# A change to a kernel

A Trainium2 kernel in raw Bass. Each change is traced through the code before it is run; then its result is given, and at the end why.

## The inputs

From the reference program:

~~~python
D_MODEL = 1024
BATCH = 1
SEQ = 512
DEPTH = 2
N_MIXERS = 2
N_HGRN_LAYERS = (DEPTH + 1) // 2
N_ATTN_LAYERS = DEPTH // 2
HGRN_EXPAND = 128
HGRN_HEADS = D_MODEL // HGRN_EXPAND
HGRN_KEY_DIM = HGRN_EXPAND
HGRN_VAL_DIM = D_MODEL // HGRN_HEADS
HGRN_QK_WIDTH = HGRN_HEADS * HGRN_KEY_DIM
HGRN_V_WIDTH = HGRN_HEADS * HGRN_VAL_DIM
HGRN_IN_WIDTH = 2 * HGRN_QK_WIDTH + 2 * HGRN_V_WIDTH
HGRN_CHUNK = 64
ATTN_HEAD_DIM = 128
DILATED_GROUPS = ((128, 1), (512, 4), (2048, 16))
HEADS_PER_GROUP = 4
N_GROUPS = len(DILATED_GROUPS)
ATTN_HEADS = HEADS_PER_GROUP * N_GROUPS
ATTN_WIDTH = ATTN_HEADS * ATTN_HEAD_DIM
ROPE_THETA = 10000.0
D_FF = ((8 * D_MODEL // 3 + 255) // 256) * 256
NORM_EPS = 1e-6
DEPTH_2 = 1
NSA_HEADS = 8
NSA_KV_GROUPS = 2
NSA_HPG = NSA_HEADS // NSA_KV_GROUPS
NSA_HEAD_DIM = 64
N_NSA_BRANCH = 3
CMP_LEN = 32
CMP_STRIDE = 16
CMP_HIDDEN = 128
SLC_LEN = 64
SLC_TOPK = 16
WINDOW = 512
Q_BLOCK = 128
FORCE_SCORE = 1.0e4
GLA_HEADS = 4
GLA_DK = 64
def setup_inputs(seed=0):
    out = dict(first_inputs(seed))
    for name, value in second_inputs(seed + 1).items():
        if name != "x":
            out[name + "_2"] = value
    return out
def setup_inputs(seed=0):
    import zlib
    import numpy as np
    out = dict(_drawn_inputs(seed))
    spreads = {}
    factors = {'hgrn_out_norm': 3.049,
     'norm_mix_2': 3.783,
     'cmp_pe_k_2': 8.0,
     'cmp_pe_v_2': 22.821,
     'gla_gate_b_2': 3.461,
     'gla_norm_2': 7.57,
     'norm_ffn_2': 12.243}
    for name, (base, spread) in spreads.items():
        noise = np.random.default_rng([zlib.crc32(name.encode()), seed]).standard_normal(out[name].shape)
        drawn = base * np.exp(spread * noise) if base else spread * noise
        out[name] = jnp.asarray(drawn.astype(out[name].dtype))
    for name, factor in factors.items():
        out[name] = (out[name] * factor).astype(out[name].dtype)
    return out
~~~

## The kernel

This version passes the check below. Parts that the changes do not touch are left out, as marked.

~~~python
import concourse.bass as bass
from concourse import mybir
from contextlib import ExitStack
F32 = mybir.dt.float32
R32 = mybir.dt.float32r
U32 = mybir.dt.uint32
ALU = mybir.AluOpType
ACT = mybir.ActivationFunctionType
AX = mybir.AxisListType
P = 128
T = 512
D = 1024
DC = D // P
# ... lines 14 to 16 left out
HEADS_H = 8
C = 128
NCH = T // C
LEVELS = 7
# ... lines 21 to 34 left out
SLOT = 11 * P
HC = FC // 2
ARENA = 28736
H_AT = ARENA - DC * T
SECTIONS = [
    ("hgrn", 4 * HEADS_H, 8 * P), ("hgrn_out", DC, 8 * P),
# ... lines 41 to 47 left out
WIDTH = {name: width for name, _, width in SECTIONS}
FIRST = {}
_n = 0
for _name, _units, _ in SECTIONS:
    FIRST[_name] = _n
# ... lines 53 to 57 left out
SPLIT = [(name, k) for name, units, _ in SECTIONS for k in range(units) if (name, k) not in PLAIN]
SPLIT_AT = {unit: n for n, unit in enumerate(SPLIT)}
def split_use(section, k, i=None, per=0):
    n = SPLIT_AT[(section, k)]
    done = n + 1 if i is None else i * per + (n + 1)
    if n < 2:
        return n % 2, done, None
    last, lk = SPLIT[n - 2]
    free = FIRST[last] + lk + 1
    return n % 2, done, free if i is None else i * per + free
def two_later(section, k):
    return SPLIT[SPLIT_AT[(section, k)] + 2]
def ring_use(section, k, i=None, per=0):
    n = FIRST[section] + k
    count = 16 * (n // RING + 1)
    return n % RING, count if i is None else i * (16 * per // RING) + count
def program(nc, a, out):
    names = """x_loaded norm_consts consts_loaded w_hi w_lo u_tmp u_hi u_lo_even u_lo_odd g_full g_hi g_lo o_full o_hi o_lo
        m_full m_hi m_lo spilled reloaded nsa_consts w_used h_ready sq_ready sq_sum ms_ready rstd lb_steps
        sig_f sig_q sig_g vf_ready forget key query silu_g log_f cum dec_in dec_out chunk_decay
        x_ready vt_ps vt_ready kt_ps kt_ready score_ps scores st_ps states o_ps o_sq o_ms o_rstd o_scaled
        gate_norm up_norm gate_sig gate_silu stored credit
        av_ready raw_ready rope_cos rope_sin qk_ready sc_ps sc_masked sc_negmax p_exp swapped mix_top mix_diff
        mix_exp mix_mass mix_sum mix_recip mix_weight swapped_back p_norm pt_ps pt_ready ao_ps ao_hi ao_lo
        nt_ready nrot_ps nrope_cos nrope_sin nrope ntm_ready ngate_ready gv_ready cmp_loaded kvpe_zero kvpe
# ... lines 83 to 89 stand in the diff
        s = {n: ctx.enter_context(nc.semaphore(n)) for n in names}
        w_ready = [ctx.enter_context(nc.semaphore(f"w_ready{r}")) for r in range(RING)]
        LINE = 1024
        base = (nc.sbuf_base + 31) // 32 * 32
        arena_at = (base + 511) // 512 * 512
        us_at = (arena_at + 4 * ARENA + LINE - 1) // LINE * LINE
        ctx.enter_context(nc.sbuf_tensor("below", [P, (arena_at - base) // 4], F32))
        arena = sb("arena", ARENA)
        ctx.enter_context(nc.sbuf_tensor("between", [P, (us_at - arena_at) // 4 - ARENA], F32))
        h = arena[:, H_AT:ARENA].rearrange("p (c t) -> p c t", c=DC)
        hid = nc.alloc_sbuf_tensor_at("hid", [P, 2, HC, T], R32, offset=arena_at)
        ao_split = nc.alloc_sbuf_tensor_at("ao_split", [P, 2, GROUPS * HPG, T], R32, offset=arena_at)
        us = ctx.enter_context(nc.sbuf_tensor("u_split", [P, 2, DC, T], R32))
        ws = ctx.enter_context(nc.sbuf_tensor("w_split", [P, 2, 2, SLOT], R32))
        ring = sb("ring", RING, SLOT)
        rs = sb("rs_norm", T)
        gains = sb("gains_sb", NORMS, DC)
        ident = sb("ident_sb", P)
        ones = sb("ones_sb", P)
        lvl_mask = sb("lvl_mask_sb", LEVELS, P // 2)
        reset = sb("reset_sb", T)
        small = sb("small", 16)
        hgain, ggain, eps, waited = [small[:, n:n + 1] for n in range(4)]
# ... lines 113 to 123 left out
        ps = ctx.enter_context(nc.psum_tensor("ps", [P, 8, 512], F32))
        def views(used=0):
            at = [used]
            def take(*shape):
                n = 1
                for x in shape:
                    n *= x
                v = arena[:, at[0]:at[0] + n]
                at[0] += n
                assert at[0] <= ARENA, at[0]
                if len(shape) == 2:
                    v = v.rearrange("p (a b) -> p a b", a=shape[0])
                if len(shape) == 3:
                    v = v.rearrange("p (a b c) -> p a b c", a=shape[0], b=shape[1])
                return v
            return take
        take = views(used=2 * HC * T)
        sq_, sf_, sg_ = take(T), take(T), take(T)
        vf, fg, key0, qry0, lf = take(T), take(T), take(T), take(T), take(T)
        key = [key0, arena[:, 8 * T:9 * T]]
        qry = [qry0, arena[:, 9 * T:10 * T]]
        sgl, bcum = take(T), take(T)
        dec = take(LEVELS + 2, T)
        vT = take(NCH, C)
        kT = take(NCH, C)
        sc_mat = take(T)
        st = take(NCH, P)
        chd = take(NCH)
        osq, ors, otmp = take(T), take(T), take(T)
# ... lines 153 to 158 stand in the diff
        omlb, lb = lbt[:, 6], lbt[:, 5]
        take = views()
        take(GROUPS * HPG, T)
        aV = take(GROUPS, TT * T).rearrange("p g (b n) -> p g b n", b=TT)
        scm = take(4 * T)
        PTs = take(4 * T)
        QK = [take(2 * GROUPS, T) for _ in range(2)]
        raw, tsin = take(2, T), take(2, T)
        own0, stats, e_mix = take(2, TT), take(2, GROUPS, TT), take(GROUPS, TT)
        top, z_sum, z_rec, w0 = [take(TT) for _ in range(4)]
        assert 48 * T + 60 <= H_AT
        SC = [scm[:, 0:1024].rearrange("p (b n) -> p b n", b=4), scm[:, 1024:1536].rearrange("p (b n) -> p b n", b=4),
              scm[:, 1536:2048].rearrange("p (b n) -> p b n", b=4)]
        SC_BANKS = [ps[:, 4:6].rearrange("p a (b n) -> p (a b) n", b=2), ps[:, 6].rearrange("p (b n) -> p b n", b=4),
                    ps[:, 7].rearrange("p (b n) -> p b n", b=4)]
        take = views()
        gdec = take(LEVELS + 2, T)
        gsc, gst, gosq, gors = take(T), take(NCH, P), take(T), take(T)
        gkT = take(3 * P)
        gsig, gsr = take(T), take(2, T)
        la, qg, kg = take(2, T), take(2, T), take(2, T)
        vG = take(TT, HEADS_G * P)
        gchd = take(2, NCH)
        zab, lrS = arena[:, 11 * T:13 * T].rearrange("p (a t) -> p a t", a=2), arena[:, 10 * T:11 * T]
        ngate = take(TT, 3 * HEADS_N)
        hsig, hidk, kc = take(2, 2 * NB), take(2 * NB), take(NB)
        cmx, csum, crec, cw = [take(TT, HEADS_N) for _ in range(4)]
        nmax, nneg, nsum, nrec, nw = [take(2, TT) for _ in range(5)]
        take = views(used=28 * T)
# ... lines 188 to 191 left out
        take = views(used=H_AT)
# ... lines 193 to 198 left out
        shared = arena[:, 0:5120]
# ... lines 200 to 203 left out
        take = views(used=2 * HC * T)
        msig, mtmp = take(4, T), take(2, T)
        assert 2 * HC * T + 6 * T <= 28 * T
        def tokens(g, b):
            return slice(b * P, (b + 1) * P) if g == 0 else slice(b, T, RESIDUES)
# ... lines 209 to 223 left out
        def _(sp):
# ... lines 225 to 228 left out
            for name, units, width in SECTIONS:
                w, n0 = a["w_" + name], FIRST[name]
# ... lines 231 to 238 left out
                if loops > 1:
                    with sp.Fori(0, loops) as i:
                        for k in range(k0, k0 + RING):
                            r = (n0 + k) % RING
                            sp.wait_ge(s["w_used"], i * RING + (n0 + k - RING + 1))
# ... lines 244 to 246 left out
                for k in range(k0, units):
                    r = (n0 + k) % RING
                    sp.wait_ge(s["w_used"], n0 + k - RING + 1)
# ... lines 250 to 269 left out
        def _(pe):
# ... lines 271 to 277 left out
            def unit(section, k, act, bank, i=None, per=0, n=8, ready=None, part=None):
                r, v, _ = split_use(section, k, i, per)
                lo, hi = part or (0, n)
                if lo == 0:
                    pe.wait_ge(s["w_lo"], v)
                for c in range(lo, hi):
                    if ready is not None:
                        ready(c)
                    w = slice(c * P, (c + 1) * P)
                    nc.tensor.matmul(ps[:, bank], ws[:, 0, r, w], act[:, 0, c], start=c == 0, stop=False)
                    nc.tensor.matmul(ps[:, bank], ws[:, 0, r, w], act[:, 1, c], start=False, stop=False)
                    m = nc.tensor.matmul(ps[:, bank], ws[:, 1, r, w], act[:, 0, c], start=False, stop=c == n - 1)
                return m
            THIRDS = ((0, 3), (3, 6), (6, 8))
            def used(m):
                m.then_inc(s["w_used"], 1)
# ... lines 294 to 298 left out
            def u_chunk(m):
                def ready(c):
                    pe.wait_ge(s["u_lo_odd"] if c % 2 else s["u_lo_even"], 4 * m + c // 2 + 1)
                return ready
            def project(section, k_upd, act, sem):
                def chunk(c):
                    pe.wait_ge(sem, c + 1)
                with pe.Fori(0, DC // RING) as i:
                    for j in range(RING):
                        pe.wait_ge(s["h_ready"], i * RING + (8 * k_upd + j + 1))
                        used(unit(section, j, act, j % 2, i, RING, ready=None if j else chunk))
            def ffn(f, k_upd, m):
                for half in range(2):
                    gu, down, G = f"gu{f}{'ab'[half]}", f"down{f}{'ab'[half]}", HC * (2 * f + half)
                    def tile(j, i=None, ready=None):
                        at = G + j + 1 if i is None else i * 2 + (G + j + 1)
                        pe.wait_ge(s["g_full"], at)
                        if ready is not None:
                            pe.wait_ge(s["h_ready"], h_done(k_upd - 1, DC - 2))
                        used(unit(gu, 2 * j, us, 2 * (j % 2), i, 4, ready=ready))
                        if ready is not None:
                            mean_square((1, 3, 6)[f])
                            pe.wait_ge(s["h_ready"], h_done(k_upd - 1, DC - 1))
                        used(unit(gu, 2 * j + 1, us, 2 * (j % 2) + 1, i, 4))
                    tile(0, ready=None if half else u_chunk(m))
# ... lines 324 to 330 left out
                    with pe.Fori(0, DC // 4) as i:
                        for j in range(4):
                            pe.wait_ge(s["h_ready"], i * 4 + (8 * (k_upd + half) + j + 1))
                            used(unit(down, j, hid, 4 + j % 2, i, 4, n=HC, ready=hid_chunk if j == 0 else None))
            BANK = (1, 0, 2, 3)
            FREED = ("sig_f", "query", "silu_g", "vf_ready")
            def hgrn_project(head, k, ready=None, part=None):
                name, first, *loop = hgrn_unit(head, k)
                if head != 0 and (part is None or part[0] == 0):
                    pe.wait_ge(s[FREED[k]], cnt(later(head, -1), 1, 1))
                m = unit(name, first, us, BANK[k], *loop, ready=ready, part=part)
                if part is None or part[1] == 8:
                    used(m)
            def chunk_scores(head, it, dv, k_, q_, rows, first_x=True, between=lambda n: None):
                for c in range(NCH):
                    t = slice(c * C, (c + 1) * C)
                    m = nc.tensor.matmul(ps[:, 4, t], k_[rows, t], q_[rows, t], start=True, stop=True)
                m.then_inc(s["score_ps"], 1)
                for n, levels in enumerate(LEVEL_PAIRS, 1):
# ... lines 350 to 353 left out
                    for k, l in enumerate(levels):
                        for c in range(NCH):
                            t, at = slice(c * C, (c + 1) * C), (k * NCH + c) * C // 2
# ... lines 357 to 359 left out
                    m.then_inc(s["score_ps"], 1)
                    if n < len(LEVEL_PAIRS):
                        between(n - 1)
            def chunk_states(keys, values):
                for c in range(NCH - 1):
                    m = nc.tensor.matmul(ps[:, 6, c * C:(c + 1) * C], keys(c), values(c), start=True, stop=True)
                m.then_inc(s["st_ps"], 1)
            def chunk_outputs(head, it, values, sc, stv, dv, rows):
                pe.wait_ge(s["scores"], cnt(head, 8, 8))
                pe.wait_ge(s["states"], cnt(head, 3, 3))
                pe.wait_ge(s["x_ready"], cnt(it, 9, 9))
                for c in range(NCH):
                    t = slice(c * C, (c + 1) * C)
                    m = nc.tensor.matmul(ps[:, 7, t], values(c), sc[:, t], start=True, stop=c == 0)
                    if c:
                        m = nc.tensor.matmul(ps[:, 7, t], stv[rows, c], dv[rows, L_STATE, t], start=False, stop=True)
                m.then_inc(s["o_ps"], 1)
            def output_mean_square(head, sq):
                pe.wait_ge(s["o_sq"], cnt(head, 1, 1))
                nc.tensor.matmul(ps[:, 6], ones[:], sq, start=True, stop=True).then_inc(s["o_ms"], 1)
            ALL = slice(0, P)
            LAST_HEAD = ((0, 3, 5), (0, 5, 6), (1, 0, 1))
# ... lines 382 to 390 stand in the diff
                pe.wait_ge(s["vf_ready"], cnt(head, 1, 1))
                if not last:
                    pe.wait_ge(s["o_rstd"], cnt(head, 2, 2))
                for c in range(NCH):
                    m = nc.tensor.transpose(ps[:, 3 if last else 6, c * C:(c + 1) * C], vf[:, c * C:(c + 1) * C], ident[:])
                m.then_inc(s["vt_ps"], 1)
                x = (head if isinstance(head, int) else head[1]) % 2
                pe.wait_ge(s["key"], cnt(head, 1, 1))
                pe.wait_ge(s["query"], cnt(head, 1, 1))
                more = not last
                chunk_scores(head, head, dec, key[x], qry[x], ALL,
                             between=lambda n: hgrn_project(nxt, 2, part=THIRDS[n]) if more else hgrn_out(*LAST_HEAD[n]))
                pe.wait_ge(s["vt_ready"], cnt(head, 1, 1))
                if last:
                    pe.wait_ge(s["o_rstd"], 2 * head + 2)
                pe.wait_ge(s["x_ready"], cnt(head, 9, 8))
                for c in range(NCH - 1):
                    m = nc.tensor.transpose(ps[:, 6, c * C:(c + 1) * C], dec[:, L_END, c * C:(c + 1) * C], ident[:])
                m.then_inc(s["kt_ps"], 1)
                if more:
                    hgrn_project(nxt, 3, part=(0, 4))
                else:
                    hgrn_out(0, 6, 7)
                pe.wait_ge(s["kt_ready"], cnt(head, 1, 1))
                chunk_states(lambda c: kT[:, c], lambda c: vT[:, c])
                if more:
                    hgrn_project(nxt, 3, part=(4, 8))
                else:
                    hgrn_out(1, 1, 3)
                chunk_outputs(head, head, lambda c: vT[:, c], sc_mat, st, dec, ALL)
                if not isinstance(head, int):
                    hgrn_project(nxt2, 0)
                elif more:
                    hgrn_out(0, 0, 3)
                else:
                    hgrn_out(1, 3, 5)
                output_mean_square(head, osq)
                if not isinstance(head, int):
                    hgrn_project(nxt2, 1)
                elif last:
                    hgrn_out(1, 5, 7)
            pe.wait_ge(s["norm_consts"], 32)
            mean_square(0)
            for k in range(4):
                hgrn_project(0, k, ready=None if k else u_chunk(0))
            for k in range(2):
# ... lines 437 to 447 stand in the diff
                    w = slice(cc * width, (cc + 1) * width)
                    uh, ul = us[:, 0, c0 + cc, toks], us[:, 1, c0 + cc, toks]
                    nc.tensor.matmul(o, uh, ws[:, 0, rr, w], start=first and cc == 0, stop=False)
                    nc.tensor.matmul(o, uh, ws[:, 1, rr, w], start=False, stop=False)
                    m = nc.tensor.matmul(o, ul, ws[:, 0, rr, w], start=False, stop=last and cc == per - 1)
                return m
            mean_square(2)
            for g in range(GROUPS):
                base = 4 * (g % 2)
                for n in range(4):
                    rr, v, _ = split_use("attn_v", 4 * g + n)
                    pe.wait_ge(s["w_lo"], v)
                    if g == 0:
                        u_chunk(2)(2 * n)
                        u_chunk(2)(2 * n + 1)
                    for tt in range(TT):
                        if g == 2 and n == 0:
                            pe.wait_ge(s["av_ready"], tt + 1)
                        m = by_tokens(ps[:, base + tt], rr, 2, 512, 2 * n, tokens(g, tt), n == 0, n == 3)
                    used(m)
            def qk_tile(N):
                if N >= 4:
# ... lines 470 to 472 left out
                used(unit("attn_qk", N, us, N % 4))
# ... lines 474 to 492 left out
            def attn_out(k):
                n, second = k // 8 * 4 + k % 4, k % 8 // 4
                rr, v, _ = split_use("attn_out", k)
                pe.wait_ge(s["w_lo"], v)
                rows = ps[:, n].rearrange("p (b m) -> p b m", b=TT)
                for c in range(6):
                    g, j, w = c % 3, 2 * second + c // 3, slice(c * P, (c + 1) * P)
                    oh, ol = ao_split[:, 0, g * HPG + j], ao_low(g, j)
                    nc.tensor.matmul(ps[:, n], ws[:, 0, rr, w], oh, start=not second and c == 0, stop=False)
                    nc.tensor.matmul(rows, ws[:, 0, rr, w], ol, start=False, stop=False)
                    m = nc.tensor.matmul(ps[:, n], ws[:, 1, rr, w], oh, start=False, stop=second == 1 and c == 5)
                used(m)
            def attn_core(j):
# ... lines 506 to 512 left out
                for n, g in enumerate((1, 2, 0)):
                    hd = slice(j * P, (j + 1) * P)
# ... lines 515 to 549 left out
            def fm_tile(n):
                if n >= 2:
                    pe.wait_ge(s["nt_ready"], n - 1)
                used(unit("gla_fm", n, us, n % 2, ready=None if n else u_chunk(4)))
            def token_major(section, units, per, width, base, freed=lambda tt: None, after=lambda n: None):
                for n in range(units):
                    rr, v, _ = split_use(section, n)
# ... lines 557 to 562 left out
                    used(m)
# ... lines 564 to 567 left out
            used(unit("gla_lr", 0, us, 0))
# ... lines 569 to 581 left out
            def mid(name, part=None):
                if part is None or part[0] == 0:
                    sem, v = MID_FREED[name]
                    pe.wait_ge(s[sem], v)
                m = unit("mid", MID_UNIT[name], us, MID_BANK[name], part=part)
                if part is None or part[1] == 8:
                    used(m)
# ... lines 589 to 598 left out
            def compress_hidden(x):
                pe.wait_ge(s["kvpe"], 8 * (x + 1))
                pe.wait_ge(s["nrope_sin"], x + 1)
                for half in range(2):
# ... lines 603 to 607 left out
                    used(m)
            def compress_out():
                pe.wait_ge(s["cmp_loaded"], 32)
                pe.wait_ge(s["hid"], 2)
# ... lines 612 to 617 left out
            def compressed_scores():
# ... lines 619 to 622 left out
                for tt in range(TT):
                    for hh in range(HEADS_N):
                        rows = slice(hh // 4 * HD, hh // 4 * HD + HD)
# ... lines 626 to 628 left out
            def gla_scores(hh, weave):
                p, I = hh // 2, HEADS_H + hh
                rows = slice(hh % 2 * HD, hh % 2 * HD + HD)
# ... lines 632 to 634 left out
            def gla_keys(p):
                pe.wait_ge(s["o_rstd"], 2 * (HEADS_H + 2 * p) + 2)
# ... lines 637 to 640 left out
            def gla_states(hh):
                pe.wait_ge(s["kt_ready"], HEADS_H + hh // 2 + 1)
                pe.wait_ge(s["o_rstd"], 2 * (HEADS_H + hh) + 2)
                chunk_states(lambda c: gkT[:, c * P:(c + 1) * P], lambda c: vG[:, c, hh * P:(hh + 1) * P])
            def gla_outputs(hh):
                I = HEADS_H + hh
                rows = slice(hh % 2 * HD, hh % 2 * HD + HD)
                pe.wait_ge(s["o_scaled"], I)
# ... lines 649 to 701 left out
            def nsa_scores(e):
                hh, x = divmod(e, 2)
                rows = slice(hh // 4 * HD, hh // 4 * HD + HD)
# ... lines 705 to 722 left out
            def nsa_values(e):
# ... lines 724 to 727 left out
                vcols = slice(x * P + hh // 4 * HD, x * P + hh // 4 * HD + HD)
                rows = slice(hh % 2 * HD, hh % 2 * HD + HD)
# ... lines 730 to 735 left out
            pe.wait_ge(s["o_scaled"], HEADS_H + HEADS_G)
# ... lines 737 to 746 left out
            for j in range(DC):
                b = 4 * (j % 2)
                pe.wait_ge(s["merged"], j + 1)
                if j == 1:
                    pe.wait_ge(s["oa_acc"], HEADS_N)
                used(unit("merge", 3 * j, us, b))
                used(unit("merge", 3 * j + 1, us, b + 1))
# ... lines 754 to 762 left out
                used(m)
            project("mix_out", 7, hid, s["m_lo"])
# ... lines 765 to 767 left out
        def _(act):
            def hi(section, k, i=None, per=0):
                r, v = ring_use(section, k, i, per)
                slot, _, free = split_use(section, k, i, per)
                w = WIDTH[section]
                if free is not None:
                    act.wait_ge(s["w_used"], free)
                act.wait_ge(w_ready[r], v)
                nc.scalar.copy(ws[:, 0, slot, 0:w], ring[:, r, 0:w]).then_inc(s["w_hi"], 1)
            def norm(n, nxt=None):
                m = NORM_INPUT[n]
                for c in range(DC):
                    if n == 0:
                        act.wait_ge(s["x_loaded"], 16 * 8)
                    else:
                        act.wait_ge(s["h_ready"], h_done(NORM_AFTER[n], c))
# ... lines 784 to 796 left out
            def early_norm(n, section, nxt, weights=lambda c: None):
                m = NORM_INPUT[n]
                for c in range(DC):
# ... lines 800 to 804 left out
                    act.wait_ge(s["h_ready"], h_done(NORM_AFTER[n], c))
# ... lines 806 to 818 left out
            def ffn(f, nxt):
                for half in range(2):
                    gu, down, G = f"gu{f}{'ab'[half]}", f"down{f}{'ab'[half]}", HC * (2 * f + half)
                    def tile(j, i=None):
# ... lines 823 to 833 left out
                        dst = hid[:, 0, j] if i is None else hid[:, 0, bass.ds(i * 2 + j, 1)].rearrange("p a t -> p (a t)")
# ... lines 835 to 846 left out
            def decay_exps(it, dv, part):
                lo, hi, ready = ((5, 7, 2), (3, 5, 4), (0, 3, 7), (7, 8, 8))[part]
                act.wait_ge(s["dec_in"], cnt(it, 8, ready))
# ... lines 850 to 858 left out
            def output_rstd(head, r):
                act.wait_ge(s["o_ms"], cnt(head, 1, 1))
                nc.scalar.activation(r, ps[:, 6], ACT.Ln, scale=1.0 / P, bias=eps[:, 0:1]).then_inc(s["o_rstd"], 1)
                act.wait_ge(s["o_rstd"], cnt(head, 2, 3))
                nc.scalar.activation(r, r, ACT.Exp, scale=-0.5).then_inc(s["o_rstd"], 1)
            act.wait_ge(s["credit"], 2)
            norm(0, "hgrn")
            def hgrn_sigmoid(head, k, dst, done):
                src = (1, 0, 2)[k]
                act.wait_ge(s["w_used"], cnt(head, 4, FIRST["hgrn"] + k + 1))
                if head != 0 and k:
                    act.wait_ge(s[("", "query", "silu_g")[k]], cnt(later(head, -1), 1, 1))
                nc.scalar.activation(dst, ps[:, src], ACT.Sigmoid).then_inc(s[done], 1)
# ... lines 872 to 874 left out
            def hgrn_value(head):
                act.wait_ge(s["w_used"], cnt(head, 4, FIRST["hgrn"] + 4))
# ... lines 877 to 895 left out
            def hgrn_head(head):
# ... lines 897 to 909 left out
                if more:
                    hi(*hgrn_unit(nxt2, 0)) if not isinstance(head, int) else hi("hgrn_out", 0)
# ... lines 912 to 914 left out
                    hi(*hgrn_unit(nxt2, 1)) if not isinstance(head, int) else hi("hgrn_out", 1)
# ... lines 916 to 921 left out
                output_rstd(head, ors)
                act.wait_ge(s["o_full"], cnt(head, 1, 1))
                dst = (hid[:, 0, head] if isinstance(head, int) else
                       hid[:, 0, bass.ds(head[0] * 2 + head[1], 1)].rearrange("p a t -> p (a t)"))
# ... lines 926 to 929 left out
            early_norm(1, "hgrn_out", "gu0a")
            ffn(0, "attn_v")
            norm(2, "attn_v")
            for g in range(GROUPS):
                for k in range(4 * g + 2, 4 * g + 6):
                    hi("attn_v", k) if k < 12 else hi("attn_qk", k - 12)
                for tt in range(TT):
                    act.wait_ge(s["w_used"], FIRST["attn_v"] + 4 * (g + 1))
# ... lines 938 to 940 left out
            def take_raw(N, weights=True):
                if weights:
                    qk_weights(N + 2)
                act.wait_ge(s["w_used"], FIRST["attn_qk"] + N + 1)
# ... lines 945 to 1001 left out
            def take_fm(section, k, bank, dst, scale=1.0):
                act.wait_ge(s["w_used"], FIRST[section] + k + 1)
# ... lines 1004 to 1009 left out
            act.wait_ge(s["w_used"], FIRST["gla_lr"] + 1)
# ... lines 1011 to 1021 left out
            for tt in range(TT):
                act.wait_ge(s["w_used"], FIRST["gla_v"] + 4)
# ... lines 1024 to 1034 left out
            for tt in range(TT):
                act.wait_ge(s["w_used"], FIRST["nsa_tm"] + 2)
# ... lines 1037 to 1043 left out
            def output_gate(n):
                name = f"r{n}"
                ahead("mid", MID_UNIT[name])
                act.wait_ge(s["w_used"], FIRST["mid"] + MID_UNIT[name] + 1)
# ... lines 1048 to 1053 left out
            def hidden_sigmoid(x):
                act.wait_ge(s["w_used"], FIRST["mid"] + MID_UNIT["wv1" if x else "wk1"] + 1)
# ... lines 1056 to 1086 left out
            for g in range(2):
                for k in range(4):
                    rows = slice(32 * k, 32 * k + 32)
# ... lines 1090 to 1125 left out
            for j in range(DC):
                for k in range(2):
                    hi("merge", 3 * (j + 1) + k) if j + 1 < DC else hi("mix_out", k)
                    act.wait_ge(s["w_used"], FIRST["merge"] + 3 * j + k + 1)
# ... lines 1130 to 1134 left out
                nc.scalar.copy(hid[:, 0, j], mtmp[:, j % 2]).then_inc(s["m_hi"], 1)
# ... lines 1136 to 1143 left out
        def _(pool):
            def lo(section, k, i=None, per=0):
                slot, done, _ = split_use(section, k, i, per)
                r, _ = ring_use(section, k)
                w = WIDTH[section]
                pool.wait_ge(s["w_hi"], done)
                nc.gpsimd.tensor_tensor(ws[:, 1, slot, 0:w], ring[:, r, 0:w], ws[:, 0, slot, 0:w].bitcast(F32),
# ... lines 1151 to 1172 left out
            def ffn(f):
                for half in range(2):
                    gu, down, G = f"gu{f}{'ab'[half]}", f"down{f}{'ab'[half]}", HC * (2 * f + half)
                    def tile(j, i=None):
# ... lines 1177 to 1179 left out
                        dst, src = ((hid[:, 1, j], hid[:, 0, j]) if i is None else
                                    [hid[:, x, bass.ds(i * 2 + j, 1)].rearrange("p a t -> p (a t)") for x in (1, 0)])
# ... lines 1182 to 1220 left out
            def hgrn_head(head):
# ... lines 1222 to 1225 left out
                elif head == HEADS_H - 2:
                    hgrn_decayed(nxt, {4: lambda: lo("hgrn_out", 0), 7: lambda: lo("hgrn_out", 1)})
                pool.wait_ge(s["o_hi"], cnt(head, 1, 1))
                dst, src = ((hid[:, 1, head], hid[:, 0, head]) if isinstance(head, int) else
                            [hid[:, x, bass.ds(head[0] * 2 + head[1], 1)].rearrange("p a t -> p (a t)") for x in (1, 0)])
                nc.gpsimd.tensor_tensor(dst, otmp, src.bitcast(F32), ALU.subtract).then_inc(s["o_lo"], 1)
# ... lines 1232 to 1234 left out
            early_norm(1, "hgrn_out", "gu0a")
# ... lines 1236 to 1287 left out
            for j in range(DC):
# ... lines 1289 to 1291 left out
                nc.gpsimd.tensor_tensor(hid[:, 1, j], mtmp[:, j % 2], hid[:, 0, j].bitcast(F32), ALU.subtract
# ... lines 1293 to 1296 left out
        def _(dve):
            def norm(n, done=None):
# ... lines 1299 to 1304 left out
                for c in range(DC):
                    if m is not None and c >= 4:
                        dve.wait_ge(s["u_lo_odd"] if c % 2 else s["u_lo_even"], 4 * m + (c - 4) // 2 + 1)
                    nc.vector.scalar_tensor_tensor(out=h[:, c] if m is None else utmp[:, c % 4], in0=h[:, c],
                                                   scalar=gains[:, n, c:c + 1], in1=rs[:], op0=ALU.mult, op1=ALU.mult
                                                   ).then_inc(done if m is None else s["u_tmp"], 1)
# ... lines 1311 to 1316 left out
            def add_square(n, c):
# ... lines 1318 to 1320 left out
                nc.vector.tensor_tensor(nacc, nsq[:, 0] if c == 1 else nacc, nsq[:, c % 4], ALU.add
                                        ).then_inc(s["sq_sum"], 1)
            def early_input(n, c):
                m = NORM_INPUT[n]
                if c >= 4:
                    dve.wait_ge(s["u_lo_odd"] if c % 2 else s["u_lo_even"], 4 * m + (c - 4) // 2 + 1)
                dve.wait_ge(s["h_ready"], h_done(NORM_AFTER[n], c))
                nc.vector.tensor_scalar(utmp[:, c % 4], h[:, c], gains[:, n, c:c + 1], None, ALU.mult
                                        ).then_inc(s["u_tmp"], 1)
                if c >= 2:
                    add_square(n, c - 1)
                if c % 2:
                    dve.wait_ge(s["u_hi"], 8 * m + c + 1)
                    nc.vector.tensor_tensor(us[:, 1, c], utmp[:, c % 4], us[:, 0, c].bitcast(F32), ALU.subtract
                                            ).then_inc(s["u_lo_odd"], 1)
            def residual_and_input(section, norm):
                for c in range(DC):
                    dve.wait_ge(s["w_used"], FIRST[section] + c + 1)
                    nc.vector.tensor_tensor(h[:, c], h[:, c], ps[:, c % 2], ALU.add).then_inc(s["h_ready"], 1)
                    early_input(norm, c)
            def residual(section, base, norm=None):
                loops = DC if norm is None else DC // 2
                with dve.Fori(0, loops // 2) as i:
                    for j in range(2):
                        dve.wait_ge(s["w_used"], i * 2 + (FIRST[section] + j + 1))
                        hj = h[:, bass.ds(i * 2 + j, 1)].rearrange("p a t -> p (a t)")
                        nc.vector.tensor_tensor(hj, hj, ps[:, base + j], ALU.add).then_inc(s["h_ready"], 1)
                for j in range(loops, DC):
                    dve.wait_ge(s["w_used"], FIRST[section] + j + 1)
                    nc.vector.tensor_tensor(h[:, j], h[:, j], ps[:, base + j % 2], ALU.add).then_inc(s["h_ready"], 1)
                    for c in {5: (1, 2, 3), 6: (4, 5), 7: (6,)}.get(j, ()):
                        add_square(norm, c)
            def ffn(f, norm):
                for half in range(2):
                    gu, down, G = f"gu{f}{'ab'[half]}", f"down{f}{'ab'[half]}", HC * (2 * f + half)
                    def tile(j, i=None, first=False):
# ... lines 1357 to 1360 left out
                        dve.wait_ge(s["w_used"], at(FIRST[gu] + 2 * j + 1, 4))
# ... lines 1362 to 1364 left out
                        dve.wait_ge(s["w_used"], at(FIRST[gu] + 2 * j + 2, 4))
# ... lines 1366 to 1381 left out
            nc.vector.memset(start[:, 1:2], 0.0).then_inc(s["h_ready"], 2)
            nc.vector.memset(start[:, 3:4], 0.0).then_inc(s["merged"], 2)
            nc.vector.memset(lbt[:, 7, 0:1], 0.0).then_inc(s["o_lo"], 1)
            nc.vector.memset(start[:, 2:3], 0.0).then_inc(s["o_rstd"], 2)
# ... lines 1386 to 1388 left out
            def cumulate(it, b, log_decay):
                nc.vector.tensor_tensor_scan(b, reset[:], log_decay, 0.0, ALU.mult, ALU.add).then_inc(s["cum"], 1)
# ... lines 1391 to 1408 left out
            def gather_scores(head, sc, after=lambda n: None):
                dve.wait_ge(s["score_ps"], cnt(head, 5, 1))
                nc.vector.tensor_tensor(sc.rearrange("p (c t) -> p c t", c=NCH), ps[:, 4].rearrange("p (c t) -> p c t", c=NCH),
                                        ident[:, None, :].broadcast_to((P, NCH, P)), ALU.mult).then_inc(s["scores"], 1)
                after(0)
                for n, levels in enumerate(LEVEL_PAIRS, 1):
                    dve.wait_ge(s["score_ps"], cnt(head, 5, n + 1))
                    for k, l in enumerate(levels):
                        done, mm = LEVELS - l, 1 << l
                        dve.wait_ge(s["scores"], cnt(head, 8, done))
                        pv = ps[:, 4 + n % 2, k * T // 2:(k + 1) * T // 2].rearrange("p (c b m) -> p c b m", c=NCH, m=mm)
                        sv = sc.rearrange("p (c b h m) -> p c b h m", c=NCH, h=2, m=mm)[:, :, :, 1]
                        mk = lvl_mask[:, l].rearrange("p (b m) -> p b m", m=mm)[:, None].broadcast_to((P, NCH, P // 2 // mm, mm))
                        nc.vector.memset(waited[:], 0.0)
                        nc.vector.copy_predicated(sv, mk.bitcast(U32), pv).then_inc(s["scores"], 1)
                        after(done)
            def chain_states(head, it, stv, ends):
                dve.wait_ge(s["st_ps"], cnt(head, 1, 1))
                nc.vector.tensor_copy(stv[:, 1], ps[:, 6, 0:C]).then_inc(s["states"], 1)
                for c in (1, 2):
                    dve.wait_ge(s["states"], cnt(head, 3, c))
                    dve.wait_ge(s["chunk_decay"], cnt(it, 1, 1))
                    nc.vector.scalar_tensor_tensor(out=stv[:, c + 1], in0=stv[:, c], scalar=ends[:, c:c + 1],
                                                   in1=ps[:, 6, c * C:(c + 1) * C], op0=ALU.mult, op1=ALU.add
                                                   ).then_inc(s["states"], 1)
# ... lines 1434 to 1440 stand in the diff
            norm(0)
            dve.wait_ge(s["consts_loaded"], ALL_CONSTANTS)
            lbs = s["lb_steps"]
            nc.vector.tensor_tensor(lbt[:, 3], lbl[:, 0], lbl[:, 1], ALU.max).then_inc(lbs, 1)
            dve.wait_ge(lbs, 1)
            nc.vector.tensor_tensor(lbt[:, 3], lbt[:, 3], lbl[:, 2], ALU.max).then_inc(lbs, 1)
            dve.wait_ge(lbs, 2)
            for r in range(3):
                nc.vector.tensor_tensor(lbt[:, r], lbl[:, r], lbt[:, 3], ALU.subtract).then_inc(lbs, 1)
            dve.wait_ge(lbs, 6)
            nc.vector.tensor_tensor(lbt[:, 3], lbt[:, 0], lbt[:, 1], ALU.add).then_inc(lbs, 1)
            dve.wait_ge(lbs, 7)
            nc.vector.tensor_tensor(lbt[:, 3], lbt[:, 3], lbt[:, 2], ALU.add).then_inc(lbs, 1)
            dve.wait_ge(lbs, 8)
            nc.vector.reciprocal(lbt[:, 4], lbt[:, 3]).then_inc(lbs, 1)
            dve.wait_ge(lbs, 9)
            nc.vector.tensor_tensor(lb, lbt[:, 0], lbt[:, 4], ALU.mult).then_inc(lbs, 1)
            dve.wait_ge(lbs, 10)
            nc.vector.tensor_scalar(omlb, lb, -1.0, 1.0, ALU.mult, ALU.add).then_inc(lbs, 1)
            dve.wait_ge(lbs, 11)
            def hgrn_gates(head):
                x = (head if isinstance(head, int) else head[1]) % 2
                col = bass.ds(head[0] * 2 + head[1], 1) if not isinstance(head, int) else slice(head, head + 1)
                dve.wait_ge(s["sig_f"], cnt(head, 1, 1))
                nc.vector.tensor_scalar(fg, sf_, omlb[:, col], lb[:, col], ALU.mult, ALU.add).then_inc(s["forget"], 1)
                dve.wait_ge(s["forget"], cnt(head, 1, 1))
                nc.vector.tensor_scalar(key[x], fg, -1.0, 1.0, ALU.mult, ALU.add).then_inc(s["key"], 1)
# ... lines 1468 to 1474 left out
            exponents(0, bcum, lf, dec)
            def hgrn_head(head):
                nxt = later(head, 1)
                more = head != HEADS_H - 1
                def prepare(n):
                    if n == 0:
                        dve.wait_ge(s["scores"], cnt(head, 8, 1))
                        hgrn_silu(head)
                    if not more:
                        return
                    if n == 0:
                        hgrn_gates(nxt)
                    if n == 2:
                        dve.wait_ge(s["log_f"], cnt(nxt, 1, 1))
                        dve.wait_ge(s["dec_out"], cnt(head, 5, 5))
                        cumulate(nxt, bcum, lf)
                    for l in {3: (6, 5), 4: (4, 3), 6: (2, 1), 7: (0,)}.get(n, ()):
                        level_exponents(bcum, dec, l)
                gather_scores(head, sc_mat, prepare)
                chain_states(head, head, st, chd)
                if more:
                    end_exponents(bcum, dec)
# ... lines 1497 to 1503 stand in the diff
                dve.wait_ge(s["raw_ready"], N + 1)
                for lower in (0, 64):
                    src, dst = slice(lower, lower + 64), slice(64 - lower, 128 - lower)
                    nc.vector.tensor_tensor(tsin[dst, N % 2], ps[src, N % 4], sin_a[src], ALU.mult
                                            ).then_inc(s["rope_sin"], 1)
                dve.wait_ge(s["rope_sin"], 2 * N + 2)
                dve.wait_ge(s["rope_cos"], N + 1)
                qk, x, y = QK[N // 6 % 2][:, N % 6], raw[:, N % 2], tsin[:, N % 2]
                if N % 6 == 0:
                    qk, x, y = by_query(0, qk), in_order(x), in_order(y)
                nc.vector.tensor_tensor(qk, x, y, ALU.add).then_inc(s["qk_ready"], 1)
            def masked_max(j, g):
                dve.wait_ge(s["sc_ps"], 3 * j + g + 1)
                mask = win_mask[:] if g == 0 else res_mask[:, g - 1:g].broadcast_to((P, TT, P))
                nc.vector.scalar_tensor_tensor(out=SC[g], in0=SC_BANKS[g], scalar=float(P) ** -0.5, in1=mask,
                                               op0=ALU.mult, op1=ALU.add).then_inc(s["sc_masked"], 1)
                dve.wait_ge(s["sc_masked"], 3 * j + g + 1)
                nc.vector.tensor_reduce(own0[:, 0] if g == 0 else stats[:, 0, g], SC[g], AX.X, ALU.max, negate=True
                                        ).then_inc(s["sc_negmax"], 1)
            def mix_tops(j):
                dve.wait_ge(s["p_exp"], 12 * j + 4)
                for r in range(RESIDUES):
# ... lines 1526 to 1534 left out
            def weigh(j):
# ... lines 1536 to 1539 left out
                nc.vector.tensor_reduce(z_sum, stats[:, 1].rearrange("p g r -> p r g"), AX.X, ALU.add).then_inc(s["mix_sum"], 1)
# ... lines 1541 to 1581 left out
            for n in range(DC):
                dve.wait_ge(s["w_used"], FIRST["attn_out"] + n // 4 * 8 + 4 + n % 4 + 1)
                nc.vector.tensor_tensor(h[:, n], h[:, n], ps[:, n], ALU.add).then_inc(s["h_ready"], 1)
                early_input(3, n)
            ffn(1, 4)
            norm(4, s["h_ready"])
# ... lines 1588 to 1593 left out
            def add_sin(x):
# ... lines 1595 to 1597 left out
                nc.vector.tensor_tensor(dst, dst, nsin[:, x % 2], ALU.add).then_inc(s["nrope"], 1)
            def block_inputs(x):
                dve.wait_ge(s["kvpe_zero"], 2)
                dve.wait_ge(s["nt_ready"], 6 + x)
                for g in range(2):
                    src = slice(g * HD, (g + 1) * HD)
                    kv = kvraw[src, x].rearrange("p (n l o) -> p o l n", l=8, o=2)
                    pos = pos_kv[src, x].rearrange("p (l o) -> p o l", o=2)
                    for odd in range(2):
                        for hi in range(2):
                            dst = kvp[odd * HD:(odd + 1) * HD, x, 8 * hi:8 * hi + 8, g * NB:g * NB + 31]
                            nc.vector.tensor_tensor(dst, kv[:, odd, :, hi:hi + 31],
                                                    pos[:, odd, 8 * hi:8 * hi + 8, None].broadcast_to((HD, 8, 31)),
                                                    ALU.add).then_inc(s["kvpe"], 1)
            def hidden_silu(x):
                dve.wait_ge(s["hid_sig"], x + 1)
                if x == 0:
                    nc.vector.tensor_tensor(hidk, hsig[:, 0], ps[:, 2, 0:2 * NB], ALU.mult).then_inc(s["hid"], 1)
                    return
                for g in range(2):
                    src = slice(g * NB, (g + 1) * NB)
# ... lines 1619 to 1621 left out
                m.then_inc(s["hid"], 1)
            SH = (P, TT, HEADS_N, NB)
            mk = cmp_mask[:].rearrange("p k (t n) -> p k t n", t=TT)
            def compressed_shift():
                cs = ps[:, 2:4].rearrange("p g (t h n) -> p g t h n", t=TT, h=4)
                dve.wait_ge(s["cs_ps"], 1)
                for g in range(2):
                    nc.vector.tensor_tensor(sC[:, :, 4 * g:4 * g + 4], cs[:, g],
                                            mk[:, 0, :, None, :].broadcast_to((P, TT, 4, NB)), ALU.add
# ... lines 1631 to 1635 left out
            def compressed_weights():
                dve.wait_ge(s["cs_exp"], 1)
                nc.vector.tensor_reduce(csum, sC, AX.X, ALU.add).then_inc(s["cs_sum"], 1)
# ... lines 1639 to 1651 left out
            def gla_scaled(hh):
                I = HEADS_H + hh
                dve.wait_ge(s["o_rstd"], 2 * I + 4)
                nc.vector.scalar_tensor_tensor(out=goT[:, hh], in0=ps[:, 7], scalar=ggain[:, 0:1], in1=gors,
                                               op0=ALU.mult, op1=ALU.mult).then_inc(s["o_scaled"], 1)
            def gla_gated(hh):
                dve.wait_ge(s["o_scaled"], HEADS_H + hh + 1)
# ... lines 1659 to 1661 left out
            for p in range(2):
                nc.vector.tensor_scalar(la[:, p], ps[:, 2 + p], gbias[:, p:p + 1], None, ALU.add).then_inc(s["z_b"], 1)
# ... lines 1664 to 1711 left out
            def nsa_stats(i, x):
                base = ps[:, 3 * x:3 * x + 3].rearrange("p a n -> p (a n)")
                dve.wait_ge(s["ns_ps"], i * 2 + (x + 1))
                for tt in range(TT):
                    diag = base[:, BOFF[tt] + tt * P:BOFF[tt] + (tt + 1) * P]
                    nc.vector.tensor_tensor(diag, diag, res_mask[:, 0], ALU.add).then_inc(s["ns_masked"], 1)
# ... lines 1718 to 1734 left out
            def nsa_add(i, odd):
                dve.wait_ge(s["no_ps"], i * 4 + (2 * odd + 2))
                rows = slice(odd * HD, odd * HD + HD)
                o = oaT[rows, i] if isinstance(i, int) else oaT[rows, bass.ds(i, 1)].rearrange("p a t -> p (a t)")
                nc.vector.tensor_tensor(o, o, ps[rows, 6 + odd], ALU.add).then_inc(s["oa_acc"], 1)
# ... lines 1740 to 1761 left out
            for j in range(DC):
                b, x = 4 * (j % 2), 2 * (j % 2)
                dve.wait_ge(s["w_used"], FIRST["merge"] + 3 * j + 3)
                dve.wait_ge(s["mg_sig"], 2 * j + 2)
                nc.vector.tensor_tensor(msig[:, x], msig[:, x], ps[:, b + 2], ALU.mult).then_inc(s["mg_a"], 1)
                nc.vector.tensor_tensor(msig[:, x + 1], msig[:, x + 1], ps[:, b + 3], ALU.mult).then_inc(s["merged"], 1)
                dve.wait_ge(s["mg_a"], j + 1)
                dve.wait_ge(s["merged"], j + 3)
                if j >= 2:
                    dve.wait_ge(s["m_lo"], j - 1)
                nc.vector.tensor_tensor(mtmp[:, j % 2], msig[:, x], msig[:, x + 1], ALU.add).then_inc(s["m_full"], 1)
            dve.wait_ge(s["reloaded"], 16)
            residual_and_input("mix_out", 6)
# ... lines 1775 to 1884 left out
~~~

## The check

Each version is built for the chip and then run in the instruction-level simulator with its race detector on. The run must end, and the outputs must be finite and agree with the reference within bounds. A version can fail by a data race, a semaphore race, a deadlock, NaN or inf, wrong values, a read of memory that it has not written, or a refusal by the build. The simulator fills memory that was never written with NaN and refuses most reads of bytes that still belong to an earlier tile.

## Change 1, to the kernel above

~~~diff
--- before.py
+++ after.py
@@ -83,7 +83,7 @@
         hid_sig hid kc_ps kc_ready vc_ps vbd cs_ps cs_masked cs_max cs_sub cs_exp cs_sum cs_rec cs_gate cs_valid cs_w
         ct_ps ct_ready co_ps oa_ready ns_ps ns_masked ns_max ns_neg ns_exp nt_ps npt_ready no_ps n_rec n_w ns_scaled
         oa_acc gz_ps z_b z_abs z_exp z_ln z_min log_a gr_sig gr_silu gb_ready mg_sig mg_a
-        merged""".split()
+        merged lone""".split()
     with ExitStack() as ctx:
         def sb(name, *shape):
             return ctx.enter_context(nc.sbuf_tensor(name, [P, *shape], F32))
@@ -153,6 +153,7 @@
         lbl = arena[:, 10 * T:10 * T + 3 * DC].rearrange("p (a b) -> p a b", a=3)
         lbt = arena[:, 10 * T + 32:10 * T + 32 + 8 * DC].rearrange("p (a b) -> p a b", a=8)
         L_END, L_STATE = LEVELS, LEVELS + 1
+        sqg = arena[:, 8 * T:10 * T].rearrange("p (a t) -> p a t", a=2)
         take = views(used=2 * HC * T)
         sgate, gtmp = take(2, T), take(2, T)
         nsq, utmp, nacc, gnorm = take(4, T), take(4, T), take(T), take(2, T)
@@ -382,9 +383,14 @@
             def hgrn_out(k, lo, hi):
                 if lo == 0:
                     pe.wait_ge(s[("query", "sig_f")[k]], HEADS_H)
-                m = unit("hgrn_out", k, hid, k, ready=lambda c: pe.wait_ge(s["o_lo"], c + 2), part=(lo, hi))
-                if hi == DC:
-                    used(m)
+                unit("hgrn_out", k, hid, k, n=DC - 1, ready=lambda c: pe.wait_ge(s["o_lo"], c + 2), part=(lo, hi))
+            def hgrn_out_lone(k):
+                r, _, _ = split_use("hgrn_out", k)
+                c, lone = DC - 1, ps[:, 4 + k % 2]
+                w = slice(c * P, (c + 1) * P)
+                nc.tensor.matmul(lone, ws[:, 0, r, w], hid[:, 0, c], start=True, stop=False)
+                nc.tensor.matmul(lone, ws[:, 0, r, w], hid[:, 1, c], start=False, stop=False)
+                used(nc.tensor.matmul(lone, ws[:, 1, r, w], hid[:, 0, c], start=False, stop=True))
             def hgrn_head(head):
                 nxt, nxt2 = later(head, 1), later(head, 2)
                 last = head == HEADS_H - 1
@@ -437,11 +443,13 @@
                 hgrn_project(1, k)
             pe.wait_ge(s["consts_loaded"], ALL_CONSTANTS)
             over_heads(pe, hgrn_head)
-            hgrn_out(0, 7, DC)
-            hgrn_out(1, 7, DC)
+            pe.wait_ge(s["o_lo"], HEADS_H + 1)
+            hgrn_out_lone(0)
+            hgrn_out_lone(1)
             for k in range(2, DC):
                 pe.wait_ge(s["h_ready"], k + 1)
-                used(unit("hgrn_out", k, hid, k % 2))
+                unit("hgrn_out", k, hid, k % 2, n=DC - 1)
+                hgrn_out_lone(k)
             ffn(0, 1, 1)
             def by_tokens(o, rr, per, width, c0, toks, first, last):
                 for cc in range(per):
@@ -1434,7 +1442,10 @@
             def head_output(head, gain, r, tmp, gate, dst, done):
                 dve.wait_ge(s["o_sq"], cnt(head, 1, 1))
                 nc.vector.scalar_tensor_tensor(out=tmp, in0=ps[:, 7], scalar=gain[:, 0:1], in1=gate,
-                                               op0=ALU.mult, op1=ALU.mult).then_inc(s["o_scaled"], 1)
+                                               op0=ALU.mult, op1=ALU.mult
+                                               ).then_inc(done if head == HEADS_H - 1 else s["o_scaled"], 1)
+                if head == HEADS_H - 1:
+                    return
                 dve.wait_ge(s["o_scaled"], cnt(head, 1, 1))
                 dve.wait_ge(s["o_rstd"], cnt(head, 2, 4))
                 nc.vector.tensor_tensor(dst, tmp, r, ALU.mult).then_inc(done, 1)
@@ -1497,7 +1508,16 @@
                 dve.wait_ge(s["o_lo"], cnt(head, 1, 1))
                 head_output(head, hgain, ors, otmp, sgl, otmp, s["o_full"])
             over_heads(dve, hgrn_head)
-            residual_and_input("hgrn_out", 1)
+            dve.wait_ge(s["o_rstd"], 2 * HEADS_H + 2)
+            for c in range(DC):
+                dve.wait_ge(s["w_used"], FIRST["hgrn_out"] + c + 1)
+                if c >= 2:
+                    dve.wait_ge(s["lone"], 2 * c - 2)
+                nc.vector.tensor_tensor(sqg[:, c % 2], ps[:, 4 + c % 2], ors, ALU.mult).then_inc(s["lone"], 1)
+                nc.vector.tensor_tensor(h[:, c], h[:, c], ps[:, c % 2], ALU.add).then_inc(s["lone"], 1)
+                dve.wait_ge(s["lone"], 2 * c + 2)
+                nc.vector.tensor_tensor(h[:, c], h[:, c], sqg[:, c % 2], ALU.add).then_inc(s["h_ready"], 1)
+                early_input(1, c)
             ffn(0, 2)
             norm(2)
             def rope(N):
~~~

### Trace

1. Hunks in order.
 - Names: adds semaphore `lone`.
 - Views: adds `sqg` over `arena[:, 8*T:10*T]`.
 - PE `hgrn_out`: `n=DC-1`, so chunks 0..6 only, banks 0/1, no `used`. New `hgrn_out_lone(k)` does chunk 7 into bank 4 + k%2 and increments `w_used`.
 - PE tail: waits `o_lo` 9, runs the lone parts of units 0 and 1, then units 2..7 each followed by its lone part.
 - DVE `head_output`: head 7's first instruction increments `done` (`o_full`) instead of `o_scaled`, then returns.
 - DVE tail: waits `o_rstd` 18, scales banks 4/5 by `ors` into `sqg`, adds banks 0/1 and `sqg` to `h`, with `lone` and `h_ready`.

2. Is the split group well formed? In `unit`, `stop=c == n - 1` now falls at c = 6. Unit 0 runs (0,3) in head 6, then (3,5), (5,6), (6,7). Unit 1 runs (0,1), (1,3), (3,5), (5,7). Each covers 0..6 once, with start at c = 0 and stop at c = 6. `part[1]` never reaches 8, and the `used` call is gone from `hgrn_out`, so `w_used` comes only from the lone part. One increment per unit, in unit order, as before.

3. Are chunk operands ready? The memset gives `o_lo` 1, and head c brings it to c + 2. Chunk 6 waits 8 and the lone part waits `HEADS_H + 1` = 9, which is head 7's low part. That part is computed by Pool from `hid[:, 0, 7]`, so the high part is complete too.

4. Are banks 4 and 5 free at the first lone matmul? They last held head 7's scores. `gather_scores` reads `ps[:, 4 + n % 2]` and increments `scores`; PE has waited `scores` at cnt(7, 8, 8) = 64 in `chunk_outputs`. That closes the reuse. Matmul start=True in bank 4 affects no open group, since units 0..7 accumulate in banks 0/1.

5. Reuse by units 2..7: PE waits `h_ready` k + 1. The memset gave 2, so k = 2 waits 3, which is the DVE's final add of c = 0. That add waited `lone` 2, so the reads of bank 4 and bank 0 have completed. For k = 7 the wait is 8, meaning c = 5, whose banks are 5 and 1. The chain is closed by `dve.wait_ge(s["lone"], 2 * c + 2)`.

6. Weight slots: unit k's lone part reads `ws[:, :, r]` before its own `used`, and the refill of that slot waits for `w_used`. Matmuls complete in program order, so the increment covers the earlier reads.

7. Bytes of `sqg`: columns 8T..10T are `key[1]` and `qry[1]`, or `hid[:, 0, 8..9]`. HGRN writes only `hid[:, 0, 0..7]`. The last head's keys and queries feed PE scores and the decayed products; PE waited for those products through `x_ready` before the lone matmuls, and DVE waits `w_used` for unit 0. The FFN writes `hid` columns 8 and 9 only after DVE-produced tiles, which follow this loop on DVE. `nsq` and `utmp` lie from 26T to 34T (HC = 11), while `ors` sits past 45T, so `early_input` does not overwrite `ors` during the loop.

8. DVE loop, c = 0: `sqg[0]` gives `lone` 1, the bank add gives 2, wait 2, add gives `h_ready` 3. c = 2 waits `lone` 2, which covers writes of c = 0 but not the final read of `sqg[0]`. That read is covered by `early_input(1, 0)`, which waits `h_ready` for the chunk before going on. c = 7 waits 12, then 16. The second write of `h` follows a wait on the first. Each operation has at most one PSUM input: bank with `ors`, bank with `h`, `h` with `sqg`.

9. Values: the statistic is produced with an all-ones matmul, hence equal across partitions for a token. The projection contracts partitions only, so scaling chunk 7's product by `ors` per token afterwards is equivalent. `o_rstd` starts at 2 and gains 2 per head: 18 after head 7, matching `2 * HEADS_H + 2`, so the Exp is done.

10. Does the last head's `otmp` reach ACT? DVE writes it after `o_lo` 8 and raises `o_full` to 8. ACT waits cnt(7, 1, 1) = 8 and copies. The inputs to the operation are unchanged.

11. What of the removed `o_scaled` increment? Before, heads 0..7 each gave one: `dve.wait_ge(s["o_scaled"], cnt(head, 1, 1))` directly after the increment fits a count starting at 0, so HGRN left 8. Now heads 0..6 leave 7. No printed line of the diff adds the eighth or lowers a later wait.

12. Who uses the later count? `gla_outputs(hh)` has `pe.wait_ge(s["o_scaled"], I)` with I = `HEADS_H + hh`; at hh = 0 this is 8. The next increment is in `gla_scaled(0)`, which first waits `o_rstd` at 2*8 + 4 = 20. After HGRN it is 18. The two missing increments come from `output_rstd`, which waits `o_ms` for iteration 8, which PE produces in `output_mean_square` only after the outputs of that head and their squares. PE is stopped at 8 with the count at 7, and DVE is stopped at 20. That is a cycle.

13. Could another printed increment save it? The only others are `gla_scaled`, four in all. The total is 7 + 4 = 11, while PE later has `pe.wait_ge(s["o_scaled"], HEADS_H + HEADS_G)` = 12, and `gla_gated(hh)` waits 9 + hh right after an increment that now gives 8 + hh. These exact waits agree with an original total of 12. Lines 1386 to 1388 are left out, but an extra initial increment there would make each of these waits one too weak in the passing code; nothing printed suggests one.

14. Does anything fail earlier? The FFN's mean square bank is in left-out lines. It needs the square of `h` chunk 7, which follows `h_ready` for c = 7 and so the last read of bank 5. No earlier race shows in the printed lines.

15. Weighing: the lone-chunk arithmetic, banks and `lone` counts close. The dropped `o_scaled` increment is met on every schedule, at the first GLA head. The forecast is that PE waits for ever for `o_scaled` 8 while DVE waits for `o_rstd` 20.

Verdict before the run: it deadlocks (chance of passing: 4 in 100).

### Result

The version deadlocked.

~~~text
DeadlockException: Deadlock detected!
simulate(): machine quiescent with 19 timeline(s) still parked — deadlock:
  core 0 I-11284: parked on SemWait { wait: SyncWait { sync_type: semaphore, id: 103, ant_name: Some("w_hi"), wait_mode: sem_ge_imm, wait_value: Some(229), wait_reg: None }, receive_overhead_ns: 35 }
  core 0 I-13240: parked on SemWait { wait: SyncWait { sync_type: semaphore, id: 153, ant_name: Some("o_rstd"), wait_mode: sem_ge_imm, wait_value: Some(20), wait_reg: None }, receive_overhead_ns: 7 }
  core 0 I-14271: parked on SemWait { wait: SyncWait { sync_type: semaphore, id: 121, ant_name: Some("w_used"), wait_mode: sem_ge_reg, wait_value: None, wait_reg: Some("SP_tmp_763") }, receive_overhead_ns: 0 }
[cut]
~~~

## Trying a fix

Steps 11 and 12 found it: `o_scaled` stays at 7, below the 8 of `gla_outputs(0)`. The `o_rstd` 20 line fits `gla_scaled(0)`; `w_hi` 229 is likely Pool starved behind; the `o_scaled` line is cut. Head 7 must supply the eighth increment, which keeps every later count.

~~~diff
--- before.py
+++ after.py
@@ -1446,4 +1446,6 @@
                                                ).then_inc(done if head == HEADS_H - 1 else s["o_scaled"], 1)
                 if head == HEADS_H - 1:
+                    dve.wait_ge(done, HEADS_H)
+                    nc.vector.memset(waited[:], 0.0).then_inc(s["o_scaled"], 1)
                     return
                 dve.wait_ge(s["o_scaled"], cnt(head, 1, 1))
~~~

After `o_full` reaches 8, the memset raises `o_scaled` to 8, so the count again means that head 7 has read bank 7; the GLA heads bring it to 12. `waited` is already a scratch column that DVE alone is seen to write. `o_full` keeps eight increments. The remaining risk is a fault in left-out lines that the deadlock hid, such as a later reuse of `ors`, since the trace's bank and `lone` counts hold on recount. Chance of passing: 88 in 100.

The patched version passed the check.

The run confirms that the eighth `o_scaled` increment lets the program end with agreeing outputs; the patched version was not run on a chip. The patch cures the fault and keeps the lone chunk's split. `dve.wait_ge(done, HEADS_H)` is more order than bank 7 needs, since PE already waits `o_lo` 9.

## Why change 1 failed

The deciding rule comes from the code: an absolute wait counts on every earlier increment of its semaphore. Before the change, each head's first instruction in `head_output` raised `o_scaled`, so HGRN always handed over 8 and the GLA waits started from there.

Bank 7's last HGRN read is ordered apart from that count: its increment of `o_full` leads to the `o_lo` 9 that PE waits for. A chip would hang too, since the Trainium skill's page on debugging hangs lists an unsatisfiable set of semaphore waits as a cause (not run).

The trace in hindsight. The forecast was right, and steps 11 and 12 decided it. The message fits step 12's count for DVE; PE's wait is not in the printed part. One side remark is false as written: step 7 says HGRN writes only `hid[:, 0, 0..7]`, but Pool also writes the low parts to `hid[:, 1, head]`. With HC = 11 those lie from 11T to 19T, clear of `sqg`, so the step's conclusion stands.

Step 12's path from PE to `o_ms` for iteration 8, step 13's absence of another increment and step 14's bank for the mean square rested partly on left-out lines. The patched version supports step 13, since one added increment was enough. It also settles, for the simulator, the doubts closed in steps 2 to 10 on the split group, banks 4 and 5, `sqg` and the `ors` scaling.

To carry over. When a change adds, moves or drops a `then_inc`, even for one trip of a loop only, recount that semaphore and test the count against every later wait on it, including waits in later sections that reuse the semaphore.
